# A change to a kernel

A Trainium2 kernel in raw Bass. Each change is traced through the code before it is run; then its result is given, and at the end why.

## The inputs

From the reference program:

~~~python
D_MODEL = 1024
BATCH = 1
SEQ = 1024
DEPTH = 2
DEC_BATCH = 8
DEC_SEQ = 1
PAST_LEN = 8192
PAGE_SIZE = 128
F32 = jnp.float32
MLA_HEADS = 8
MLA_Q_LORA = 384
MLA_KV_LORA = 256
MLA_NOPE = 64
MLA_ROPE = 32
MLA_V = 64
MLA_KV_DIM = MLA_KV_LORA + MLA_ROPE
MLA_Q_BLOCK = 128
ROPE_BASE = 10000.0
GLA_HEADS = 4
GLA_DK = 64
GLA_DV = 128
GLA_GATE_RANK = 16
GLA_TAU = 16.0
GLA_CHUNK = 64
DIL_PAIRS = ((128, 1), (512, 4), (2048, 16))
DIL_GROUPS = 3
DIL_HPG = 8
DIL_HD = 64
D_FF = -(-8 * D_MODEL // (3 * 256)) * 256
N_EVEN = (DEPTH + 1) // 2
N_ODD = DEPTH // 2
DN_ALPHA = (2.0 * DEPTH) ** 0.25
DN_BETA = (8.0 * DEPTH) ** -0.25
SPLIT_A = (MLA_Q_LORA, MLA_KV_DIM, GLA_HEADS * GLA_DK, GLA_HEADS * GLA_DK, GLA_HEADS * GLA_DV, GLA_GATE_RANK, GLA_HEADS * GLA_DV)
IN_A = MLA_Q_LORA + MLA_KV_DIM + 2 * GLA_HEADS * GLA_DK + 2 * GLA_HEADS * GLA_DV + GLA_GATE_RANK
MIX_A = MLA_HEADS * MLA_V + GLA_HEADS * GLA_DV
IN_C = 3 * DIL_GROUPS * DIL_HPG * DIL_HD
~~~

The reference program's inputs, by name, type and shape:

~~~text
x_prompt: float32 [1, 1024, 1024]
x_sample: float32 [8, 1, 1024]
cache_mla: float32 [1, 640, 128, 288]
state_gla: float32 [1, 8, 4, 64, 128]
cache_dil_w128: float32 [1, 8, 128, 2, 8, 64]
cache_dil_w512: float32 [1, 8, 512, 2, 8, 64]
cache_dil_w2048: float32 [1, 8, 2048, 2, 8, 64]
page_table: int32 [8, 64]
w_in_a: float32 [1, 1024, 2224]
mla_q_norm: float32 [1, 384]
mla_w_uq: float32 [1, 384, 768]
mla_kv_norm: float32 [1, 256]
mla_w_uk: float32 [1, 256, 8, 64]
mla_w_uv: float32 [1, 256, 8, 64]
gla_w_gate2: float32 [1, 16, 256]
gla_b_gate: float32 [1, 256]
gla_norm: float32 [1, 128]
w_out_a: float32 [1, 1024, 1024]
w_in_c: float32 [1, 1024, 4608]
w_out_c: float32 [1, 512, 1024]
ffn_w_in: float32 [2, 1024, 5632]
ffn_w_out: float32 [2, 2816, 1024]
ln_g: float32 [2, 2, 1024]
ln_b: float32 [2, 2, 1024]
~~~

## The kernel

This version passes the check below. Parts that the changes do not touch are left out, as marked.

~~~python
from contextlib import ExitStack
import numpy as np
import concourse.bass as bass
from concourse import mybir
from concourse.alu_op_type import AluOpType as ALU
F32 = mybir.dt.float32
I32 = mybir.dt.int32
ACT = mybir.ActivationFunctionType
AX = mybir.AxisListType
RMAX = bass.bass_isa.ReduceOp.max
P = 128
D, SEQ, DEC = 1024, 1024, 8
T = SEQ + DEC
KD = D // P
NCH, C = 3, T // 3
NT = SEQ // P
QL, KVL, ROPE, NOPE, VH, NH = 384, 256, 32, 64, 64, 8
# ... lines 18 to 32 left out
T_GR, T_GQ, T_GK, T_CQ, T_CKV, T_MISC, N_A = 0, 4, 6, 8, 11, 13, 14
SLOT = KF * P
A_X = 0
A_RING = A_X + KD * T
A_CONST = A_RING + 2 * SLOT
CONST_SIZE = 4900
A_SW = A_CONST + CONST_SIZE
SW_SIZE = 2 * 512 + NH * KVL + 2 * 512 + 256
A_PB = A_SW + SW_SIZE
A_GV = A_PB + N_A * T
A_TMP = A_GV + (NT + 1) * 512
A_END = 53200
A_TOP = A_PB + 4 * T
A_L = A_CONST + CONST_SIZE
def build(nc, io):
    ctx = ExitStack()
    with ctx:
        arena = ctx.enter_context(nc.sbuf_tensor("arena", [P, A_END], F32))
# ... lines 51 to 53 left out
        ps = ctx.enter_context(nc.psum_tensor("ps", [P, 8, 512], F32))
        def sem(name):
            return ctx.enter_context(nc.semaphore(name))
        def at(off, *dims):
            n = int(np.prod(dims))
            v = arena[:, off:off + n]
            if len(dims) == 2:
                v = v.rearrange("p (a b) -> p a b", a=dims[0])
            elif len(dims) == 3:
                v = v.rearrange("p (a b c) -> p a b c", a=dims[0], b=dims[1])
            return v
        X = at(A_X, KD, T)
        slot = [at(A_RING + u * SLOT, SLOT) for u in range(2)]
        o = A_CONST
        ident = at(o, P); o += P
        ones = at(o, P); o += P
# ... lines 70 to 90 left out
        w_uv = at(o, 2, 512); o += 1024
        w_g2 = at(o, 256)
        PB = at(A_PB, N_A, T)
        GV = at(A_GV, NT + 1, 512)
        loaded = [sem("w_loaded0"), sem("w_loaded1")]
        w_used = sem("w_used")
        const_in = sem("const_in")
        x_in = [sem(f"x_in{c}") for c in range(NCH)]
        ready = [sem("tile_ready0"), sem("tile_ready1")]
        free = [sem("tile_free0"), sem("tile_free1")]
        ffn_ready, ffn_gate, ffn_free = sem("ffn_ready"), sem("ffn_gate"), sem("ffn_free")
        out_done = sem("out_done")
        scratch = io["scratch"]
        consts_in = [(arena[:, A_CONST:A_CONST + 3552], io["main"]), (par[:, 0:91], io["par"]),
                     (bias64.rearrange("p g k -> p (g k)"), io["b64"]), (arena[:, A_SW:A_SW + SW_SIZE], io["sw"]),
                     ]
        N_CONST = len(consts_in)
        phase = {e: sem("phase_" + e) for e in ("pe", "act", "dve")}
        link_sem = {e: sem("link_" + e) for e in ("pe", "act", "dve", "pool")}
        link_n = {"pe": 0, "act": 0, "dve": 0, "pool": 0}
        def link(e, eng, ins):
            link_n[e] += 1
            ins.then_inc(link_sem[e], 1)
            eng.wait_ge(link_sem[e], link_n[e])
        def enter(eng, k):
            for e in phase:
                eng.wait_ge(phase[e], k)
        def leave(e, eng, last=None):
            if last is not None:
                link(e, eng, last)
            eng.sem_inc(phase[e], 1)
        def chunk(c):
            return slice(c * C, (c + 1) * C)
# ... lines 124 to 135 stand in the diff
                    sp.wait_ge(s, v)
                    sp.dma_start(slot[u][:, 0:kt * P],
                                 dram[bass.ds(first + 2 * i + u, 1)].rearrange("o p n -> (o p) n")).then_inc(loaded[u], 16)
        def tiles_used(tb):
            return lambda u, i: (ready[u], 3 * (tb // 2) + 3 * i)
        def normed(n):
            return lambda pe, c: pe.wait_ge(ln_out, (n * NCH + c + 1) * KD)
        def pe_tiles(pe, lb, tb, n, kt, rhs, chunk_in=None):
            with pe.Fori(0, n // 2) as i:
                for u in range(2):
                    w = w_tiles(u, kt)
                    pe.wait_ge(loaded[u], 16 * i + 16 * (lb // 2 + 1))
                    for c in range(NCH):
                        pe.wait_ge(free[u], 3 * i + 3 * (tb // 2) + c + 1)
                        if chunk_in is not None and u == 0:
                            chunk_in(pe, c)
                        for k in range(kt):
                            mm = pe.matmul(ps[:, 3 * u + c, 0:C], w[:, k, :], rhs(k)[:, chunk(c)],
                                           start=(k == 0), stop=(k == kt - 1))
                        mm.then_inc(ready[u], 1)
        def act_copy_tiles(act, tb, n, dst):
            with act.Fori(0, n // 2) as i:
                for c in range(NCH):
                    act.wait_ge(ready[0], 3 * i + 3 * (tb // 2) + c + 1)
                    act.copy(dst[:, bass.ds(2 * T * i + c * C, C)], ps[:, c, 0:C]).then_inc(free[0], 1)
        def dve_copy_tiles(dve, tb, n, dst):
            with dve.Fori(0, n // 2) as i:
                for c in range(NCH):
                    dve.wait_ge(ready[1], 3 * i + 3 * (tb // 2) + c + 1)
                    dve.tensor_copy(dst[:, bass.ds(2 * T * i + T + c * C, C)], ps[:, 3 + c, 0:C]).then_inc(free[1], 1)
        def dve_residual_tiles(dve, tb, n):
            flat = arena[:, A_X:A_X + KD * T]
            with dve.Fori(0, n // 2) as i:
# ... lines 169 to 175 left out
        def pe_rows(pe, lb, rb, tokens):
            n = 0
            for half in range(2):
                pe.wait_ge(loaded[half], 16 * (lb // 2 + 1))
                w = slot[half][:, 0:KD * 256].rearrange("p (k n) -> p k n", k=KD)
                for tt in range(NT + 1):
# ... lines 182 to 185 left out
                    for k in range(KD):
                        mm = pe.matmul(ps[0:m, 6 + n % 2, 0:256], X[:, k, sl], w[:, k, :],
                                       start=(k == 0), stop=(k == KD - 1))
# ... lines 189 to 197 left out
        ROWS = 2 * (NT + 1)
        def sp_rows(sp, dram, prev):
            for half in range(2):
                for s, v in prev(half):
                    sp.wait_ge(s, v)
                sp.dma_start(slot[half][:, 0:KD * 256], dram[half]).then_inc(loaded[half], 16)
        def rows_used(rb):
            return lambda u: [(tok_ready, rb + (u + 1) * (NT + 1))]
        ln_sum, ln_cen, ln_sqr, ln_var, ln_rstd, ln_scl, ln_out = (
            sem(x) for x in ("ln_sum", "ln_cen", "ln_sqr", "ln_var", "ln_rstd", "ln_scl", "ln_out"))
        LN_SQ = [at(A_L + q * KD * C, KD, C) for q in range(2)]
        LN_R = [at(A_L + 2 * KD * C + q * C, C) for q in range(2)]
        def pe_ln(pe, n):
            for c in range(NCH):
                for k in range(KD):
                    mm = pe.matmul(ps[:, c, 0:C], ones[:, :], X[:, k, chunk(c)], start=(k == 0), stop=(k == KD - 1))
                mm.then_inc(ln_sum, 1)
            for c in range(NCH):
                pe.wait_ge(ln_sqr, 3 * n + c + 1)
                for k in range(KD):
                    mm = pe.matmul(ps[:, 3 + c, 0:C], ones[:, :], LN_SQ[c % 2][:, k, :],
                                   start=(k == 0), stop=(k == KD - 1))
                mm.then_inc(ln_var, 1)
            leave("pe", pe, None)
        def dve_ln(dve, n):
            for c in range(NCH):
                dve.wait_ge(ln_sum, 3 * n + c + 1)
                dve.scalar_tensor_tensor(out=X[:, :, chunk(c)], in0=ps[:, c, 0:C][:, None, :].to_broadcast([P, KD, C]),
                                         scalar=-1.0 / D, in1=X[:, :, chunk(c)], op0=ALU.mult,
                                         op1=ALU.add).then_inc(ln_cen, 1)
            for c in range(NCH):
                dve.wait_ge(ln_cen, 3 * n + c + 1)
                dve.wait_ge(ln_rstd, 3 * n + c + 1)
                dve.tensor_tensor(X[:, :, chunk(c)], X[:, :, chunk(c)],
                                  LN_R[c % 2][:, None, :].to_broadcast([P, KD, C]), ALU.mult).then_inc(ln_scl, 1)
            leave("dve", dve, None)
        def act_ln(act, n, l, s):
            def scale_shift(c):
                act.wait_ge(ln_scl, 3 * n + c + 1)
                for k in range(KD):
# ... lines 238 to 249 left out
            act.wait_ge(ln_out, (n + 1) * NCH * KD)
# ... lines 251 to 253 left out
        def pe_ffn_in(pe, lb, fb, chunk_in):
            with pe.Fori(0, KF // 2) as i:
                for u in range(2):
                    w = slot[u][:, 0:2 * KD * P].rearrange("p (g k n) -> p g k n", g=2, k=KD)
                    pe.wait_ge(loaded[u], 16 * i + 16 * (lb // 2 + 1))
                    for c in range(NCH):
# ... lines 260 to 262 left out
                        for g in range(2):
                            for k in range(KD):
                                mm = pe.matmul(ps[:, 2 * c + g, 0:C], w[:, g, k, :], X[:, k, chunk(c)],
                                               start=(k == 0), stop=(k == KD - 1))
# ... lines 267 to 294 left out
        def pe_rms(pe):
            pe.wait_ge(rms_sq, 1)
            for s, (t0, n, _, _) in enumerate(RMS):
                for c in range(NCH):
                    for k in range(n):
                        mm = pe.matmul(ps[:, 3 * s + c, 0:C], ones[:, :], RSQ[:, t0 - T_CQ + k, chunk(c)],
# ... lines 301 to 320 left out
        gq, gk = PB[:, T_GQ:T_GQ + 2, :], PB[:, T_GK:T_GK + 2, :]
# ... lines 322 to 327 left out
        def pe_gate(pe):
# ... lines 329 to 332 left out
            pe_rows(pe, LB_V, 0, lambda tt: slice(tt * P, tt * P + (P if tt < NT else DEC)))
# ... lines 334 to 349 left out
        def dve_gate(dve):
# ... lines 351 to 364 left out
            for pr in range(2):
                for n in range(NT):
                    s = slice(n * CHUNK, (n + 1) * CHUNK)
                    ins = dve.tensor_tensor_scan(TT[:, pr, s], ones[:, :], CUM[:, pr, s], 0.0, ALU.mult, ALU.add)
# ... lines 369 to 391 left out
            values(ROWS - taken[0])
            dve.wait_ge(tok_free, ROWS)
# ... lines 394 to 397 left out
        def pe_gla(pe):
            for u, (n, pr) in enumerate(GLU):
                s = slice(n * CHUNK, (n + 1) * CHUNK)
# ... lines 401 to 404 left out
                pe.transpose(ps[:, b + 3, 0:P], gk[:, pr, s], ident[:, :]).then_inc(g_kt, 1)
                if u >= 2:
                    pe.wait_ge(g_atc, u - 1)
                for hh in range(2):
                    r = slice(64 * hh, 64 * hh + 64)
# ... lines 410 to 425 left out
        def act_gla(act):
            for u, (n, pr) in enumerate(GLU):
# ... lines 428 to 430 left out
                act.copy(KT2[pr], ps[:, 4 * pr + 3, 0:P]).then_inc(g_ktc, 1)
                act.wait_ge(g_o, u + 1)
                act.wait_ge(g_st, u + 1)
                act.copy(GV[:, n, 2 * pr * P:2 * pr * P + 2 * P], ps[:, 4 * pr + 2, 0:2 * P]).then_inc(g_oc, 1)
            act.wait_ge(g_oc, len(GLU))
            leave("act", act)
        def dve_gla(dve):
            for u, (n, pr) in enumerate(GLU):
# ... lines 439 to 446 left out
                for hh in range(2):
                    r = slice(64 * hh, 64 * hh + 64)
# ... lines 449 to 458 left out
        def sp_gla_states(sp, k):
            enter(sp, k)
            for pr in range(2):
                for hh in range(2):
                    r = slice(64 * hh, 64 * hh + 64)
                    sp.dma_start(io["gla_p"][0, 0, 2 * pr + hh], ST2[pr][r, hh, :]).then_inc(out_done, 16)
            for pr in range(2):
                for hh in range(2):
                    sp.dma_start(SG[64 * hh:64 * hh + 64, :, pr, :],
                                 io["state"][0, :, 2 * pr + hh].rearrange("b k v -> k b v")).then_inc(state_in, 16)
        def sp_gla_decode_out(sp, k):
            enter(sp, k)
            for pr in range(2):
                for hh in range(2):
                    sp.dma_start(io["gla_s"][0, :, 2 * pr + hh].rearrange("b k v -> k b v"),
                                 SG[64 * hh:64 * hh + 64, :, pr, :]).then_inc(out_done, 16)
        def pe_gla_decode(pe):
            for pr in range(2):
                mm = pe.transpose(ps[0:DEC, 0, pr * P:pr * P + P], gk[:, pr, SEQ:T], ident[:, :])
# ... lines 478 to 487 left out
            for pr in range(2):
                for hh in range(2):
                    r = slice(64 * hh, 64 * hh + 64)
# ... lines 491 to 496 left out
        def dve_gla_decode(dve):
# ... lines 498 to 502 left out
            for b in range(DEC):
                for pr in range(2):
                    u = 2 * b + pr
                    dve.wait_ge(gs_st, u + 1)
                    for hh in range(2):
                        r = slice(64 * hh, 64 * hh + 64)
# ... lines 509 to 533 left out
        def pe_gnorm(pe):
            for n in range(NT + 1):
# ... lines 536 to 538 left out
                pe.matmul(ps[:, n % 8, 0:width(n)], ones[:, :], GSQ[:, n, 0:width(n)], start=True,
# ... lines 540 to 554 left out
        W_UQ = at(A_RING, 3, 1024)
# ... lines 556 to 579 left out
        def act_q(act):
            for h in range(NH):
                for c in range(NCH):
                    act.wait_ge(q_ps, 3 * h + c + 1)
                    act.copy(QH[0:64, h, chunk(c)], ps[0:64, 3 + c, 0:C]).then_inc(q_act, 1)
# ... lines 585 to 607 left out
        def pe_cache_rows(pe):
            for tt in range(NT + 1):
                m = P if tt < NT else DEC
                s = slice(tt * P, tt * P + m)
# ... lines 612 to 614 left out
                for k in range(2):
                    pe.transpose(ps[0:m, b, k * P:k * P + P], PB[:, T_CKV + k, s], ident[:, :])
                pe.transpose(ps[0:m, b, KVL:KVD], PB[64:96, T_MISC, s], ident[64:96, 64:96]).then_inc(r_ps, 1)
# ... lines 618 to 624 left out
            for ct in range(3):
                mm = pe.transpose(ps[0:96, 3, ct * DEC:(ct + 1) * DEC], newrow[0:DEC, ct * 96:(ct + 1) * 96],
                                  ident[0:DEC, 0:DEC])
            mm.then_inc(d_ps, 1)
            leave("pe", pe)
        def act_cache_rows(act):
            leave("act", act)
        def dve_cache_rows(dve):
            for tt in range(NT + 1):
                m = P if tt < NT else DEC
                dve.wait_ge(r_ps, tt + 1)
                if 2 <= tt < NT:
                    dve.wait_ge(row_out[tt % 2], 16 * (tt // 2))
                dst = KVROW[tt % 2] if tt < NT else newrow[0:DEC, :]
                dve.tensor_copy(dst, ps[0:m, tt % 2, 0:KVD]).then_inc(r_cp, 1)
            dve.wait_ge(d_ps, 1)
            for ct in range(3):
                m = 96 if ct < 2 else 64
                src = ps[0:m, 2, ct * 64:(ct + 1) * 64].rearrange("p (h b) -> p b h", h=NH)
                dve.tensor_copy(qdec[0:m, ct, :, :], src)
            dve.tensor_copy(qdec[64:96, 2, :, :], QH[64:96, :, SEQ:T].rearrange("p h b -> p b h"))
            dve.wait_ge(d_ps, 2)
            leave("dve", dve, dve.tensor_copy(newT[0:96, :, :], ps[0:96, 3, 0:3 * DEC].rearrange("p (c b) -> p c b", c=3)))
        def sp_cache_rows(sp):
            for tt in range(NT):
                sp.wait_ge(r_cp, tt + 1)
                sp.dma_start(io["mla_p"][0, 0, tt * P:(tt + 1) * P, :], KVROW[tt % 2]).then_inc(row_out[tt % 2], 16)
            sp.wait_ge(r_cp, NT + 1)
            sp.dma_start(io["mla_s"].rearrange("a b c d -> (a b c) d"), newrow[0:DEC, :]).then_inc(out_done, 16)
        V = at(A_GV, NT + 1, 512)
        o = A_TMP + NH * T
        KH = [at(o + q * SEQ, SEQ) for q in range(2)]; o += 2 * SEQ
# ... lines 657 to 665 stand in the diff
        QORDER = [i for q in range(NT // 2) for i in (q, NT - 1 - q)]
        MU = [(h, i) for h in range(NH) for i in QORDER]
        def pe_mla(pe):
            for tt in range(NT):
                if tt >= 2:
                    pe.wait_ge(v_cp, tt - 1)
                for k in range(2):
                    mm = pe.matmul(ps[:, 6 + tt % 2, :], PB[:, T_CKV + k, tt * P:(tt + 1) * P], w_uv[:, k, :],
                                   start=(k == 0), stop=(k == 1))
                mm.then_inc(v_ps, 1)
            def keys(h):
                if h >= 2:
                    pe.wait_ge(m_tc, NT * (h - 1))
                for c in range(2):
                    for k in range(2):
                        mm = pe.matmul(ps[0:64, 4 + c, :], w_uk[:, k, h * 64:h * 64 + 64],
                                       PB[:, T_CKV + k, c * 512:(c + 1) * 512], start=(k == 0), stop=(k == 1))
                mm.then_inc(kh_ps, 1)
            def scores(u):
                h, i = MU[u]
                if u % NT == 0:
                    pe.wait_ge(kh_cp, h + 1)
                if h < 2 and u % NT == 0:
                    pe.wait_ge(kh_pe, 2)
                if u >= 2:
                    pe.wait_ge(m_mask, u - 1)
                nk = (i + 1) * P
                for c in range(0, nk, 512):
                    w = min(512, nk - c)
                    mm = pe.matmul(ps[:, 2 * (u % 2) + c // 512, 0:w], QH[0:96, h, i * P:(i + 1) * P],
                                   KH[h % 2][0:96, c:c + w], start=True, stop=True)
                mm.then_inc(m_s, 1)
            def turn(u):
                h, i = MU[u]
                pe.wait_ge(m_p, u + 1)
                if u % NT == 0:
                    pe.wait_ge(kh_cp, h + 2 if h + 1 < NH else h + 1)
                if u:
                    pe.wait_ge(m_tc, u)
                for j in range(i + 1):
                    mm = pe.transpose(ps[:, 4 + j // 4, (j % 4) * P:(j % 4) * P + P], SP_[u % 2][:, j * P:(j + 1) * P],
                                      ident[:, :])
# ... lines 708 to 722 stand in the diff
                    scores(0)
                    pe.wait_ge(kh_cp, 1)
                    keys(1)
                if u + 1 < len(MU):
                    scores(u + 1)
                turn(u)
                if u:
                    values(u - 1)
# ... lines 731 to 752 stand in the diff
                               bias=m_neg[:, u % 2:u % 2 + 1], scale=MLA_SCALE,
                               accum_out=m_sum[:, u % 2:u % 2 + 1]).then_inc(m_p, 1)
                if u >= 2:
# ... lines 756 to 764 stand in the diff
            for q in range(2):
                dve.tensor_copy(KH[q][64:96, :], PB[64:96, T_MISC, 0:SEQ]).then_inc(kh_pe, 1)
            for tt in range(NT):
                dve.wait_ge(v_ps, tt + 1)
                dve.tensor_copy(V[:, tt, :], ps[:, 6 + tt % 2, :]).then_inc(v_cp, 1)
            def keys(h):
                dve.wait_ge(kh_ps, h + 1)
                dve.tensor_copy(KH[h % 2][0:64, :].rearrange("p (c t) -> p c t", c=2), ps[0:64, 4:6, :]).then_inc(kh_cp, 1)
            def mask(u):
                h, i = MU[u]
                nk = (i + 1) * P
                dve.wait_ge(m_s, u + 1)
                if u >= 2:
                    dve.wait_ge(m_t, u - 1)
                    dve.wait_ge(m_p, u - 1)
                pv = ps[:, 2 * (u % 2):2 * (u % 2) + 2, :].rearrange("p a b -> p (a b)")[:, 0:nk]
                dve.tensor_tensor_reduce(SP_[u % 2][:, 0:nk], pv, causal[:, SEQ - nk:SEQ], 1.0, NEG, ALU.add, ALU.max,
                                         m_max[:, u % 2:u % 2 + 1]).then_inc(m_mask, 1)
                dve.wait_ge(m_mask, u + 1)
                dve.tensor_scalar(m_neg[:, u % 2:u % 2 + 1], m_max[:, u % 2:u % 2 + 1], -MLA_SCALE, None,
                                  ALU.mult).then_inc(m_ng, 1)
            def finish(u):
                h, i = MU[u]
# ... lines 788 to 800 stand in the diff
            for u, (h, i) in enumerate(MU):
                if u + 1 < len(MU):
                    mask(u + 1)
# ... lines 804 to 814 stand in the diff
        assert o <= A_END - 4 * T, o
        DP = at(A_SW, 4 * 4 * P)
        PTD_ = at(A_SW + 2048, 16, 4, NH)
        o = A_SW + 2048 + 512
        QCUR = at(o, 3, NH); o += 3 * NH
        DM, DNEG, DL = at(o, 1), at(o + 1, 1), at(o + 2, 1); o += 4
        MST, LST = at(o, DEC), at(o + DEC, DEC); o += 2 * DEC
        CW, CM_, CN, CL, CX = (at(o + q * 32, 32) for q in range(5)); o += 160
        CWT = at(o, DEC); o += DEC
        assert o <= A_SW + 3072, o
        OB = at(A_CONST + 2 * P + SEQ + P, DEC, KVL)
        CROW = at(A_TOP, P)
        SELW, WNX = at(A_TOP + P, DEC, NH), at(A_TOP + 2 * P, DEC, NH)
        page_in = [sem(f"page_in{g}") for g in range(NG)]
        page_used, ptab_in, pidx_ok = sem("page_used"), sem("ptab_in"), sem("pidx_ok")
        t_ps = [sem("t_ps0"), sem("t_ps1")]
        t_cp = [sem("t_cp0"), sem("t_cp1")]
        t_sc, q_cur, d_m1, d_neg, d_p, pt_ps, pt_cp, d_oc, d_st = (
            sem(x) for x in ("t_sc", "q_cur", "d_m1", "d_neg", "d_p", "pt_ps", "pt_cp", "d_oc", "d_st"))
        x_ps, x_cp, x_act = sem("x_ps"), sem("x_cp"), sem("x_act")
        def sp_pages(sp, k):
            enter(sp, k)
            sp.dma_start(ptab, io["ptab"]).then_inc(ptab_in, 16)
            sp.dma_start(piece, io["piece"]).then_inc(ptab_in, 16)
        def pool_gather(pool, b):
            for g in range(NG):
                if b:
                    pool.wait_ge(page_used, NG * (b - 1) + g + 1)
                pool.indirect_dma_start(
                    KV[:, g * GP:(g + 1) * GP, :].rearrange("p t c -> p (t c)"), None, cache_rows,
                    bass.IndirectOffsetOnAxis(ap=pidx[:, b, g:g + 1], axis=0)).then_inc(page_in[g], 16)
        cache_rows = io["cache"][0].rearrange("n (q t) c -> (n q) (t c)", t=GP)
        def pe_pages(pe):
            with pe.Fori(0, DEC) as b:
                pe.wait_ge(d_oc, b + 1)
                pe.wait_ge(q_cur, b + 1)
                def turn(p):
# ... lines 852 to 854 left out
                    for c in range(3):
                        mm = pe.transpose(ps[0:96, 4 + p % 4, c * P:c * P + P], KV[:, p, c * 96:c * 96 + 96], ident[:, :])
# ... lines 857 to 873 left out
                for r in range(4):
                    pe.wait_ge(pt_cp, 4 * b + r + 1)
                    for q in range(4):
                        mm = pe.transpose(ps[:, 4 + r % 2, q * P:q * P + P], DP[:, (4 * r + q) * P:(4 * r + q + 1) * P],
                                          ident[:, :])
# ... lines 879 to 892 left out
            pe.transpose(ps[0:DEC, 1, 0:P], MST, ident[:, :])
            pe.transpose(ps[0:DEC, 1, P:2 * P], LST, ident[:, :]).then_inc(x_ps, 1)
            pe.wait_ge(x_cp, 1)
            pe.transpose(ps[:, 2, 0:DEC], CROW[0:DEC, :], ident[0:DEC, 0:DEC]).then_inc(x_ps, 1)
# ... lines 897 to 911 left out
        def copy_pages(eng, b, q, copy):
            for p in range(q, PAGES, 2):
                eng.wait_ge(t_ps[q], 32 * b + p // 2 + 1)
                eng.wait_ge(t_sc, 16 * b + p // 4 + 1)
                copy(KVT[p // 4 % 2][0:96, p % 4, :], ps[0:96, 4 + p % 4, 0:3 * P]).then_inc(t_cp[q], 1)
        def act_pages(act):
            act.sem_inc(t_cp[0], 2)
            act.sem_inc(t_sc, 2)
            with act.Fori(0, DEC) as b:
                copy_pages(act, b, 0, act.copy)
# ... lines 922 to 930 left out
        def dve_pages(dve):
# ... lines 932 to 973 left out
            link("dve", dve, dve.reciprocal(l, l))
# ... lines 975 to 995 left out
        def dve_mo_decode(dve):
            for q in range(2):
                r = slice(64 * q, 64 * q + 64)
                ins = dve.tensor_copy(MO[r, :, SEQ:T], ps[r, q, 0:4 * DEC].rearrange("p (f b) -> p f b", f=4))
            leave("dve", dve, ins)
        def mix_a(k):
            return MO[:, k, :] if k < 4 else PB[:, k - 4, :]
# ... lines 1003 to 1017 left out
        def block_slice(g, blk):
            if blk == NT:
                return slice(SEQ, T)
# ... lines 1021 to 1023 left out
            return slice(s, s + (P - 1) * d + 1, d)
# ... lines 1025 to 1027 left out
        KEEP = tuple(min(w, SEQ) for w, _ in DILS)
        def kept(g, blk):
            d = BLK_STRIDE[g]
            nb, r = divmod(blk, d)
            first = nb * P * d + r - (SEQ - KEEP[g])
            return None if first < 0 else (first, d)
# ... lines 1034 to 1039 left out
        def pe_key_rows(pe, g):
            base = kept_blocks(g) + 2 * g
            for n, (blk, f0, m) in enumerate(key_units(g)):
                if base + n >= 2:
                    pe.wait_ge(k_cp, base + n - 1)
                for f in range(4):
                    mm = pe.transpose(ps[0:m, (base + n) % 2, f * P:(f + 1) * P], QK[:, f0 + f, block_slice(g, blk)],
                                      ident[:, :])
# ... lines 1048 to 1066 left out
        def sp_key_rows(sp, g, k):
            base, stored = kept_blocks(g) + 2 * g, kept_blocks(g)
            for n, blk in enumerate(kept_list(g)):
                first, d = kept(g, blk)
                rows = io["dil_p"][g][0, 0, first:first + (P - 1) * d + 1:d]
# ... lines 1072 to 1075 left out
            rows = io["dil_s"][g][0, :, 0]
# ... lines 1077 to 1086 left out
        NU = 2 * NT
        def units(g):
            return [(blk, hq, 2 * P if blk >= BLK_STRIDE[g] else P) for blk in range(NT) for hq in range(2)]
        def pe_dil(pe, g):
            U, base = units(g), g * NU
            def scores(u):
# ... lines 1093 to 1095 left out
                for j in range(4):
                    h = 4 * hq + j
                    r = slice(64 * (h % 2), 64 * (h % 2) + 64)
# ... lines 1099 to 1105 left out
            def turn(u):
# ... lines 1107 to 1110 left out
                for j in range(4):
                    for side in range(nk // P):
                        mm = pe.transpose(ps[:, 4 + j // 2, (j % 2) * 2 * P + side * P:(j % 2) * 2 * P + side * P + P],
                                          DS[u % 2][:, j, side * P:side * P + P], ident[:, :])
                mm.then_inc(a_t, 1)
            def values(u):
                blk, hq, nk = U[u]
                pe.wait_ge(a_tc, base + u + 1)
                if base + u >= 2:
                    pe.wait_ge(a_oc, base + u - 1)
                for j in range(4):
                    h = 4 * hq + j
                    for side in range(nk // P):
                        kb = blk if side == nk // P - 1 else blk - BLK_STRIDE[g]
                        mm = pe.matmul(ps[:, 6 + u % 2, j * 64:j * 64 + 64], DPT[u % 2][:, j, side * P:side * P + P],
                                       VB[:, kb, h * 64:h * 64 + 64], start=(side == 0), stop=(side == nk // P - 1))
                mm.then_inc(a_o, 1)
            scores(0)
            for u in range(NU):
                if u + 1 < NU:
                    scores(u + 1)
                turn(u)
                if u:
                    values(u - 1)
            values(NU - 1)
            leave("pe", pe)
        def act_dil(act, g):
            U, base = units(g), g * NU
            def output(u):
                blk, hq, nk = U[u]
                act.wait_ge(a_o, base + u + 1)
                act.copy(OG[blk % 2][:, hq * 256:hq * 256 + 256], ps[:, 6 + u % 2, 0:256]).then_inc(a_oc, 1)
            for u, (blk, hq, nk) in enumerate(U):
                act.wait_ge(a_ng, base + u + 1)
                if hq == 0 and (g or blk >= 2):
                    act.wait_ge(og_out[blk % 2], 16 * (4 * g + blk // 2))
                for j in range(4):
# ... lines 1148 to 1156 stand in the diff
        def dve_dil(dve, g):
            U, base = units(g), g * NU
            dve.wait_ge(bias_in, 16 * (g + 1))
            def mask(u):
                blk, hq, nk = U[u]
                dve.wait_ge(a_s, base + u + 1)
                if base + u >= 2:
                    dve.wait_ge(a_t, base + u - 1)
                if hq == 0 and (g or blk >= 2):
                    dve.wait_ge(og_out[blk % 2], 16 * (4 * g + blk // 2))
                for a in range(2):
                    dve.tensor_tensor(DS[u % 2][:, a::2, 0:nk],
                                      ps[:, 2 * (u % 2) + a, :].rearrange("p (b k) -> p b k", k=2 * P)[:, :, 0:nk],
                                      BIAS[:, 4 * hq + a:4 * hq + 4:2, 2 * P - nk:2 * P], ALU.add).then_inc(a_add, 1)
                dve.wait_ge(a_add, 2 * (base + u + 1))
                mx = OG[blk % 2][:, 512 + 4 * hq:512 + 4 * hq + 4]
                link("dve", dve, dve.tensor_reduce(mx, DS[u % 2][:, :, 0:nk], AX.X, ALU.max))
                dve.tensor_scalar(DMX[:, u % 2, :], mx, -DIL_SCALE, None, ALU.mult).then_inc(a_ng, 1)
            def turned(u):
                blk, hq, nk = U[u]
                dve.wait_ge(a_t, base + u + 1)
                if base + u >= 2:
                    dve.wait_ge(a_o, base + u - 1)
                src = ps[:, 4:6, :].rearrange("p a (b k) -> p (a b) k", k=2 * P)[:, :, 0:nk]
                dve.tensor_copy(DPT[u % 2][:, :, 0:nk], src).then_inc(a_tc, 1)
            mask(0)
            for u in range(NU):
                if u + 1 < NU:
                    mask(u + 1)
                turned(u)
            dve.wait_ge(a_tc, base + NU)
            leave("dve", dve)
        def sp_dil(sp, g):
            base, d = g * NU, BLK_STRIDE[g]
# ... lines 1191 to 1215 left out
        def dve_combine(dve):
            for tt in range(NT):
# ... lines 1218 to 1227 left out
                link("dve", dve, dve.reciprocal(CD, CD))
# ... lines 1229 to 1238 left out
        def act_combine(act):
            def out(tt):
                act.wait_ge(c_t, tt + 1)
                act.copy(MX[:, :, tt * P:(tt + 1) * P], ps[:, tt % 2, :].rearrange("p (f t) -> p f t", f=4)).then_inc(c_tc, 1)
# ... lines 1243 to 1250 left out
        def pe_combine(pe):
            for n in range(2):
                pe_decode_queries(pe, n)
            for tt in range(NT):
# ... lines 1255 to 1257 left out
                for f in range(4):
                    mm = pe.transpose(ps[:, tt % 2, f * P:(f + 1) * P], CO[tt % 2][:, f * P:(f + 1) * P], ident[:, :])
# ... lines 1260 to 1266 left out
        VC0 = [slot[u][:, KD * P // 2:KD * P // 2 + 4 * 512].rearrange("p (b c) -> p b c", b=4) for u in range(2)]
# ... lines 1268 to 1283 left out
        def cached(g, kv):
            return io["dil_c"][g][0, :, ::DILS[g][1], kv].rearrange("b t h e -> t b (h e)")
# ... lines 1286 to 1318 left out
        def dve_dil_decode(dve):
# ... lines 1320 to 1331 left out
            link("dve", dve, dve.reciprocal(SIV[0:BH], SSM[0:BH]))
# ... lines 1333 to 1342 left out
            for f in range(4):
                for q in range(2):
                    r = slice(64 * q, 64 * q + 64)
# ... lines 1346 to 1353 left out
        def pe_dil_decode(pe):
# ... lines 1355 to 1357 left out
            for g in range(3):
                mm = pe.transpose(ps[0:BH, 0, g * P:(g + 1) * P], SC[:, g, :], ident[:, :])
            mm.then_inc(e_t, 1)
            pe.wait_ge(e_pn, 1)
            for g in range(3):
                pe.transpose(ps[:, 1, g * BH:(g + 1) * BH], STX[0:BH, g, 0:P], ident[0:BH, 0:BH])
                mm = pe.transpose(ps[0:DEC, 2, g * BH:(g + 1) * BH], DG[0:BH, g, :], ident[0:BH, 0:BH])
# ... lines 1365 to 1379 left out
            for half in range(2):
                for f in range(4):
                    mm = pe.transpose(ps[:, half, f * P:(f + 1) * P], OE[:, half, f * P:(f + 1) * P], ident[:, :])
# ... lines 1383 to 1387 left out
        def pe_store(pe):
            for tt in range(NT + 1):
# ... lines 1390 to 1393 left out
                for k in range(KD):
                    mm = pe.transpose(ps[0:m, 2 * (tt % 2) + k // 4, (k % 4) * P:(k % 4) * P + P],
                                      X[:, k, tt * P:tt * P + m], ident[:, :])
# ... lines 1397 to 1405 left out
        def sp_store(sp):
            for tt in range(NT + 1):
                sp.wait_ge(y_cp, tt + 1)
                dst = io["y_p"][0, tt * P:(tt + 1) * P, :] if tt < NT else io["y_s"].rearrange("a b c -> (a b) c")
# ... lines 1410 to 1418 left out
        TB_A, TB_OUTA, TB_FO0 = 0, N_A, N_A + 8
        TB_G = [TB_FO0 + 8 + 8 * g for g in range(3)]
        TB_OUTC, TB_FO1 = TB_G[2] + 8, TB_G[2] + 16
# ... lines 1422 to 1425 left out
        LB_OUTC = LB_G[2] + 10
        LB_FI1 = LB_OUTC + 8
        LB_FO1 = LB_FI1 + KF
        FB = [0, 3 * KF]
        def all_free(eng, tb):
            for u in range(2):
                eng.wait_ge(free[u], 3 + 3 * (tb // 2))
        block = ctx.enter_context(nc.Block())
        @block.sync
        def _(sp):
            def rest_of_x(u):
                if u == 0:
                    for c in range(1, NCH):
                        sp.dma_start(X[:, :, chunk(c)], io["x"][:, :, chunk(c)]).then_inc(x_in[c], 16)
                else:
                    for dst, src in consts_in:
                        sp.dma_start(dst, src).then_inc(const_in, 16)
            sp.dma_start(X[:, :, chunk(0)], io["x"][:, :, chunk(0)]).then_inc(x_in[0], 16)
            sp_tiles(sp, io["w_a"], 0, N_A, KD, lambda u: [], tiles_used(TB_A), rest_of_x)
            sp_rows(sp, io["w_gv"], lambda u: [tiles_used(TB_A)(u, N_A // 2)])
            sp.wait_ge(tok_ready, ROWS)
            sp.dma_start(W_UQ, io["w_uq"]).then_inc(uq_in, 16)
            sp_gla_states(sp, 4)
            sp_gla_decode_out(sp, 5)
            enter(sp, 7)
            sp_cache_rows(sp)
            sp_pages(sp, 9)
            sp_tiles(sp, io["w_out_a"], 0, 8, KD, rows_used(0), tiles_used(TB_OUTA))
            def layer_ffn(l, tb_before, n_before):
                sp_tiles(sp, io["w_fi"], KF * l, KF, 2 * KD, lambda u: [tiles_used(tb_before)(u, n_before // 2)],
                         lambda u, i: (ffn_ready, FB[l] + 6 * i + 3 * u - 3))
                sp_tiles(sp, io["w_fo"], 8 * l, 8, KF, lambda u: [(ffn_ready, FB[l] + 3 * KF - 3 + 3 * u)],
# ... lines 1458 to 1466 stand in the diff
                enter(sp, 17 + 3 * g)
                sp_key_rows(sp, g, 18 + 3 * g)
                if g == 1:
# ... lines 1470 to 1478 stand in the diff
        def _(pe):
            pe_tiles(pe, LB_A, TB_A, N_A, KD, lambda k: X[:, k, :], lambda pe, c: pe.wait_ge(x_in[c], 16))
            pe.wait_ge(const_in, 16 * N_CONST)
            leave("pe", pe)
            for k, f in enumerate((pe_rms, pe_gate, pe_gla, pe_gla_decode, pe_gnorm, pe_q, pe_cache_rows, pe_mla, pe_pages)):
                if f is pe_q:
                    pe.wait_ge(gn_r, NT + 1)
                else:
                    enter(pe, k + 1)
                f(pe)
            enter(pe, 10)
            leave("pe", pe)
            enter(pe, 11)
            pe_tiles(pe, LB_OUTA, TB_OUTA, 8, KD, mix_a)
            leave("pe", pe)
            enter(pe, 12)
            pe_ln(pe, 0)
            def layer_ffn(l, k):
                pe_ffn_in(pe, (LB_FI0, LB_FI1)[l], FB[l], normed(2 * l))
                leave("pe", pe)
                enter(pe, k + 1)
                pe_tiles(pe, (LB_FO0, LB_FO1)[l], (TB_FO0, TB_FO1)[l], 8, KF, lambda k: H[:, k, :])
                leave("pe", pe)
                enter(pe, k + 2)
                pe_ln(pe, 2 * l + 1)
            layer_ffn(0, 13)
            for g in range(3):
                pe_tiles(pe, LB_G[g], TB_G[g], 8, KD, lambda k: X[:, k, :], None if g else normed(1))
                pe_rows(pe, LB_G[g] + 8, ROWS * (g + 1), lambda blk: block_slice(g, blk))
                leave("pe", pe)
                enter(pe, 17 + 3 * g)
                pe_key_rows(pe, g)
                enter(pe, 18 + 3 * g)
# ... lines 1512 to 1517 left out
            pe_tiles(pe, LB_OUTC, TB_OUTC, 8, 4, lambda k: MX[:, k, :])
# ... lines 1519 to 1524 left out
        def _(act):
            act.sem_inc(free[0], 3)
            act_copy_tiles(act, TB_A, N_A, arena[:, A_PB:A_PB + N_A * T])
# ... lines 1528 to 1548 left out
            for g in range(3):
                enter(act, 16 + 3 * g)
                act_copy_tiles(act, TB_G[g], 8, arena[:, A_L:A_L + 8 * T])
                act.wait_ge(free[0], 3 + 3 * (TB_G[g] // 2 + 4))
# ... lines 1553 to 1567 left out
        def _(dve):
            dve.sem_inc(free[1], 3)
            dve.sem_inc(ffn_free, 3)
            dve_copy_tiles(dve, TB_A, N_A, arena[:, A_PB:A_PB + N_A * T])
# ... lines 1572 to 1583 left out
            def layer_ffn(l, k):
# ... lines 1585 to 1589 left out
                tb = (TB_FO0, TB_FO1)[l]
# ... lines 1591 to 1596 left out
            for g in range(3):
# ... lines 1598 to 1600 left out
                dve_copy_tiles(dve, TB_G[g], 8, arena[:, A_L:A_L + 8 * T])
                dve_rows(dve, ROWS * (g + 1), VB)
                dve.wait_ge(free[1], 3 + 3 * (TB_G[g] // 2 + 4))
                dve.wait_ge(tok_free, ROWS * (g + 2))
# ... lines 1605 to 1617 left out
            dve_residual_tiles(dve, TB_OUTC, 8)
            all_free(dve, TB_OUTC + 8)
# ... lines 1620 to 1629 left out
def shape_constants():
# ... lines 1631 to 1649 left out
    main = np.concatenate([np.eye(P, dtype=f), np.ones((P, P), f), causal, tri, cosr, sinr,
# ... lines 1651 to 1673 left out
def pack_rows(w):
    return w.reshape(KD, P, 2, 256).transpose(2, 1, 0, 3).reshape(2, P, -1)
def kernel(**inp):
# ... lines 1677 to 1705 left out
    arrays = {
        "x": x.reshape(T, KD, P).transpose(2, 1, 0),
# ... lines 1708 to 1711 left out
        "w_qk": np.concatenate([pack(np.concatenate([w_c[:, 0, g], w_c[:, 1, g]], axis=1)) for g in range(3)]),
        "w_v": np.stack([pack_rows(np.ascontiguousarray(w_c[:, 2, g])) for g in range(3)]),
        "w_out_c": pack(a["w_out_c"][0]),
# ... lines 1715 to 1719 left out
    io = {k[3:]: nc.dram_tensor(k, v.shape, mybir.dt.from_np(v.dtype), kind="ExternalInput").ap() for k, v in arrays.items()}
    io["dil_c"] = [io[f"c{g}"] for g in range(3)]
# ... lines 1722 to 1725 left out
    for name, shape in outs:
        io[name] = nc.dram_tensor("out_" + name, shape, F32, kind="ExternalOutput").ap()
    io["dil_p"], io["dil_s"] = [io[f"dp{g}"] for g in range(3)], [io[f"ds{g}"] for g in range(3)]
    io["scratch"] = {
        "o": nc.dram_tensor("scratch_o", (3, SEQ, 512 + 2 * NH), F32, kind="Internal").ap(),
        "q": nc.dram_tensor("scratch_q", (3, DEC, 512), F32, kind="Internal").ap(),
        "k": nc.dram_tensor("scratch_k", (3, DEC, 512), F32, kind="Internal").ap(),
    }
    build(nc, io)
    r = run_bass_kernel_spmd(nc, [arrays], core_ids=[0])
    return tuple(r.results[0]["out_" + name] for name, _ in outs)
~~~

## The check

Each version is built for the chip and then run in the instruction-level simulator with its race detector on. The run must end, and the outputs must be finite and agree with the reference within bounds. A version can fail by a data race, a semaphore race, a deadlock, NaN or inf, wrong values, a read of memory that it has not written, or a refusal by the build. The simulator fills memory that was never written with NaN and refuses most reads of bytes that still belong to an earlier tile.

## Change 1, to the kernel above

~~~diff
--- before.py
+++ after.py
@@ -124,12 +124,16 @@
         def w_tiles(u, kt):
             return slot[u][:, 0:kt * P].rearrange("p (k n) -> p k n", k=kt)
         def sp_tiles(sp, dram, first, n, kt, prev, own, between=None):
+            sp_first_tiles(sp, dram, first, kt, prev, between)
+            sp_next_tiles(sp, dram, first, n, kt, own)
+        def sp_first_tiles(sp, dram, first, kt, prev, between=None):
             for u in range(2):
                 for s, v in prev(u):
                     sp.wait_ge(s, v)
                 sp.dma_start(slot[u][:, 0:kt * P], dram[first + u]).then_inc(loaded[u], 16)
                 if between is not None:
                     between(u)
+        def sp_next_tiles(sp, dram, first, n, kt, own):
             with sp.Fori(1, n // 2) as i:
                 for u in range(2):
                     s, v = own(u, i)
@@ -657,9 +661,11 @@
         assert o <= A_END
         SP_ = [at(A_PB + T_CQ * T + q * SEQ, SEQ) for q in range(2)]
         PT = at(A_PB + T_CQ * T + 2 * SEQ, SEQ)
-        O = at(A_PB + T_GQ * T, NT, 512)
+        MOT = at(A_PB + T_GQ * T, 4, SEQ)
+        RS = at(A_RING, 2, SEQ)
+        DIAG = [at(A_RING + 2 * SEQ + q * P, P) for q in range(2)]
         o = A_CONST + CONST_SIZE - 64
-        m_max, m_neg, m_sum, m_inv = (at(o + 2 * q, 2) for q in range(4))
+        m_max, m_neg, m_sum = (at(o + 2 * q, 2) for q in range(3))
         v_ps, v_cp, kh_ps, kh_cp, kh_pe = (sem(x) for x in ("v_ps", "v_cp", "kh_ps", "kh_cp", "kh_pe"))
         m_s, m_mask, m_p, m_t, m_tc, m_o, m_oc = (
             sem(x) for x in ("m_s", "m_mask", "m_p", "m_t", "m_tc", "m_o", "m_oc"))
@@ -708,15 +714,17 @@
                 mm.then_inc(m_t, 1)
             def values(u):
                 h, i = MU[u]
+                r = slice(64 * (h % 2), 64 * (h % 2) + 64)
                 pe.wait_ge(m_tc, u + 1)
                 if u == 0:
                     pe.wait_ge(v_cp, NT)
                 if u >= 2:
                     pe.wait_ge(m_oc, u - 1)
                 for j in range(i + 1):
-                    mm = pe.matmul(ps[:, 6 + u % 2, 0:64], PT[:, j * P:(j + 1) * P], V[:, j, h * 64:h * 64 + 64],
-                                   start=(j == 0), stop=(j == i))
-                mm.then_inc(m_o, 1)
+                    pe.matmul(ps[r, 6 + u % 2, 0:P], V[:, j, h * 64:h * 64 + 64], PT[:, j * P:(j + 1) * P],
+                              start=(j == 0), stop=(j == i))
+                pe.wait_ge(m_dg, u + 1)
+                pe.matmul(ps[r, 6 + u % 2, P:2 * P], ones[:, 0:64], DIAG[u % 2], start=True, stop=True).then_inc(m_o, 1)
             keys(0)
             for u, (h, i) in enumerate(MU):
                 if u == 0:
@@ -731,22 +739,18 @@
                 if u % NT == NT - 1 and h + 2 < NH:
                     keys(h + 2)
             values(len(MU) - 1)
-            pe.wait_ge(m_oc, len(MU))
-            for tt in range(NT):
-                if tt >= 4:
-                    pe.wait_ge(mo_c, tt - 3)
-                for f in range(4):
-                    mm = pe.transpose(ps[:, tt % 4, f * P:(f + 1) * P], O[:, tt, f * P:(f + 1) * P], ident[:, :])
-                mm.then_inc(mo_t, 1)
             leave("pe", pe)
-        mo_t, mo_c = sem("mo_t"), sem("mo_c")
+        mo_c = sem("mo_c")
         MO = at(A_END - 4 * T, 4, T)
         def act_mla(act):
             def output(u):
                 h, i = MU[u]
+                r, s = slice(64 * (h % 2), 64 * (h % 2) + 64), slice(i * P, (i + 1) * P)
                 act.wait_ge(m_o, u + 1)
-                act.wait_ge(m_iv, u + 1)
-                act.mul(O[:, i, h * 64:h * 64 + 64], ps[:, 6 + u % 2, 0:64], m_inv[:, u % 2:u % 2 + 1]).then_inc(m_oc, 1)
+                if u % (2 * NT) == 0 and h >= 4:
+                    act.wait_ge(mo_c, h // 2 - 1)
+                act.copy(MOT[r, h // 2, s], ps[r, 6 + u % 2, 0:P])
+                act.copy(RS[r, h // 2 % 2, s], ps[r, 6 + u % 2, P:2 * P]).then_inc(m_oc, 1)
             for u, (h, i) in enumerate(MU):
                 act.wait_ge(m_ng, u + 1)
                 act.activation(SP_[u % 2][:, 0:(i + 1) * P], SP_[u % 2][:, 0:(i + 1) * P], ACT.Exp,
@@ -756,9 +760,9 @@
                     output(u - 2)
             output(len(MU) - 2)
             output(len(MU) - 1)
-            act.wait_ge(m_oc, len(MU))
-            leave("act", act)
-        m_ng, m_iv = sem("m_ng"), sem("m_iv")
+            act.wait_ge(mo_c, 2)
+            leave("act", act, act.copy(MO[:, 0:2, 0:SEQ], MOT[:, 0:2, :]))
+        m_ng, m_dg = sem("m_ng"), sem("m_dg")
         def dve_mla(dve):
             for q in range(2):
                 dve.wait_ge(row_out[q], 16 * (NT // 2))
@@ -788,13 +792,17 @@
                 nk = (i + 1) * P
                 dve.wait_ge(m_p, u + 1)
                 if u >= 2:
-                    dve.wait_ge(m_oc, u - 1)
-                dve.reciprocal(m_inv[:, u % 2:u % 2 + 1], m_sum[:, u % 2:u % 2 + 1]).then_inc(m_iv, 1)
+                    dve.wait_ge(m_o, u - 1)
+                dve.tensor_scalar(DIAG[u % 2], ident[:, :], m_sum[:, u % 2:u % 2 + 1], None, ALU.mult).then_inc(m_dg, 1)
                 dve.wait_ge(m_t, u + 1)
                 if u >= 1:
                     dve.wait_ge(m_o, u)
                 pv = ps[:, 4:6, :].rearrange("p a b -> p (a b)")[:, 0:nk]
                 dve.tensor_copy(PT[:, 0:nk], pv).then_inc(m_tc, 1)
+            def divide(pr):
+                dve.wait_ge(m_oc, 2 * NT * (pr + 1))
+                link("dve", dve, dve.reciprocal(RS[:, pr % 2, :], RS[:, pr % 2, :]))
+                dve.tensor_tensor(MOT[:, pr, :], MOT[:, pr, :], RS[:, pr % 2, :], ALU.mult).then_inc(mo_c, 1)
             keys(0)
             mask(0)
             keys(1)
@@ -804,11 +812,11 @@
                 finish(u)
                 if u % NT == NT - 1 and h + 2 < NH:
                     keys(h + 2)
-            for tt in range(NT):
-                dve.wait_ge(mo_t, tt + 1)
-                dve.tensor_copy(MO[:, :, tt * P:(tt + 1) * P], ps[:, tt % 4, :].rearrange("p (f t) -> p f t", f=4)).then_inc(mo_c, 1)
-            dve.wait_ge(mo_c, NT)
-            leave("dve", dve)
+                if u % (2 * NT) == 2 and h:
+                    divide(h // 2 - 1)
+            divide(NH // 2 - 1)
+            dve.wait_ge(mo_c, NH // 2)
+            leave("dve", dve, dve.tensor_copy(MO[:, 2:4, 0:SEQ], MOT[:, 2:4, :]))
         KV = at(A_TOP, PAGES, KVD)
         o = A_TOP + PAGES * KVD
         KVT = [at(o + q * 12 * P, 4, 3 * P) for q in range(2)]; o += 24 * P
@@ -1148,9 +1156,8 @@
                     h = 4 * hq + j
                     act.activation(DS[u % 2][:, j, 0:nk], DS[u % 2][:, j, 0:nk], ACT.Exp, bias=DMX[:, u % 2, j:j + 1],
                                    scale=DIL_SCALE, accum_out=OG[blk % 2][:, 512 + NH + h:512 + NH + h + 1]).then_inc(a_p, 1)
-                if u >= 2:
-                    output(u - 2)
-            output(NU - 2)
+                if u:
+                    output(u - 1)
             output(NU - 1)
             act.wait_ge(a_oc, base + NU)
             leave("act", act)
@@ -1458,9 +1465,9 @@
                          tiles_used((TB_FO0, TB_FO1)[l]))
             layer_ffn(0, TB_OUTA, 8)
             for g in range(3):
-                before = [tiles_used(TB_FO0)(u, 4) for u in range(2)] if g == 0 else None
-                sp_tiles(sp, io["w_qk"], 8 * g, 8, KD, (lambda u: [before[u]]) if g == 0 else rows_used(ROWS * g),
-                         tiles_used(TB_G[g]))
+                if g == 0:
+                    sp_first_tiles(sp, io["w_qk"], 0, KD, lambda u: [tiles_used(TB_FO0)(u, 4)])
+                sp_next_tiles(sp, io["w_qk"], 8 * g, 8, KD, tiles_used(TB_G[g]))
                 sp_rows(sp, io["w_v"][g], lambda u: [tiles_used(TB_G[g])(u, 4)])
                 enter(sp, 16 + 3 * g)
                 sp.dma_start(BIAS, io["bias"][g]).then_inc(bias_in, 16)
@@ -1470,9 +1477,13 @@
                     sp_dil_prefetch(sp)
                 elif g == 2:
                     sp_dil_prefetch_values(sp)
+                if g < 2:
+                    sp_first_tiles(sp, io["w_qk"], 8 * g + 8, KD, rows_used(ROWS * (g + 1)))
+                else:
+                    sp_first_tiles(sp, io["w_out_c"], 0, 4, rows_used(ROWS * 3))
                 sp_dil(sp, g)
             sp_combine(sp, 25)
-            sp_tiles(sp, io["w_out_c"], 0, 8, 4, rows_used(ROWS * 3), tiles_used(TB_OUTC))
+            sp_next_tiles(sp, io["w_out_c"], 0, 8, 4, tiles_used(TB_OUTC))
             layer_ffn(1, TB_OUTC, 8)
             sp_store(sp)
         @block.tensor
~~~

### Trace

1. Inventory, in diff order.
 - `sp_tiles` is split into `sp_first_tiles` and `sp_next_tiles`.
 - MLA buffers: `O` becomes `MOT` (4 x SEQ at tile T_GQ). `RS` (2 x SEQ) and `DIAG` (2 x 128) are new in the ring, and `m_inv` goes.
 - `values`: operands swapped, output on `ps[r, 6 + u % 2, 0:P]`, plus a sum matmul into columns P:2P that waits on `m_dg`.
 - The PE transposes, `mo_t` and PE's final `m_oc` wait go.
 - `act_mla`: `output` copies into `MOT` and `RS`, and the end writes `MO[:, 0:2]`.
 - `dve_mla`: `DIAG` replaces the reciprocal, `divide` is added, and the end writes `MO[:, 2:4]`.
 - `act_dil`: output lags by one unit instead of two.
 - SP: the first tiles of the next weights move ahead of `sp_dil`.

2. Split of `sp_tiles`. The two halves run back to back inside `sp_tiles`, with `between` passed on. The w_a call is therefore the same sequence, and `Fori(1, n // 2)` still starts at tile 2.

3. Addresses. D_FF is 2816, so KF = 22 and SLOT = 2816. A_RING = 8256, A_CONST = 13888, A_PB = 18788 + 4352 = 23140. `MOT` starts at 23140 + 4128 = 27268 and ends at 31364; `SP_` starts at 23140 + 8256 = 31396. `RS` takes ring offsets 0..2048 and `DIAG` 2048..2304, inside slot 0. `W_UQ` shares those bytes, but it is read in `pe_q` and `pe_cache_rows` enters at phase 7 before MLA at 8. Does w_out_a arrive during MLA? `sp_pages(sp, 9)` enters phase 9 first, and that load is issued after it. Further tenants of the ring in left-out lines cannot be seen.

4. Values of the new matmuls. `V[:, j, h*64..]` is [keys, 64] and `PT` block j is [keys, queries], so the product is [64, 128 queries]. Head h lands on partitions 64*(h%2) of feature block h//2, which is the layout the old transposes gave. The sum matmul gives column q = the sum over p of `DIAG[p, q]` = `m_sum[q]` on 64 partitions. Output partitions start at 0 or 64, which are legal column tiles. Its `start=True` follows the stop of the first group in that bank. By the Trainium skill on PSUM, `first_mm` clears bits and not data, so columns 0:P keep their values.

5. `m_sum` and `DIAG` reuse. Can the activation of u+2 overwrite `m_sum[u%2]` before `DIAG` of u reads it? That activation waits `m_ng >= u+3`, incremented by `mask(u+2)`, which DVE issues after `finish(u)`; closed. `DIAG[u%2]` is rewritten after `m_o >= u-1`, which includes `values(u-2)`, its last reader.

6. PSUM banks 6 and 7. `act.copy(MOT...)` has no increment; the following `RS` copy carries `m_oc`. Is the first copy covered? The Trainium skill on PSUM calls the ScalarE queue strict FIFO, though it does not say outright that completion follows. A same-engine pair with only the last one signalling appears too in `dve_cache_rows`, where the `qdec` copies rely on the `leave` of `newT`. The two activations stream in sequence, so the later increment is taken to cover both. PE then waits `m_oc >= u-1` before reusing the bank, and `divide` waits it too.

7. Deadlock trips in MLA. `finish(0)` needs `m_p` 1, makes `DIAG`, then needs `m_t` 1 from `turn(0)`. PE runs scores(1), turn(0), scores(2), turn(1), values(0). `values(0)` needs `m_tc` 1 and `m_dg` 1, both from `finish(0)`. At u = 18 DVE calls `divide(0)`, needing `m_oc` 16, i.e. output(15). ACT reaches that after activation 17, and PE reaches values(15) after turn(16). All of these depend on DVE work already issued. At u = 34 and 50 the same holds with 32 and 48. The tail `divide(3)` needs 64, which ACT supplies without new DVE work.

8. `RS` reuse. Pair 2 writes slot 0 from output(32), which waits `mo_c >= 1`, that is `divide(0)`. Output(48), h = 6, waits `mo_c >= 2`. Pair 1 uses slot 1 fresh. Each slot receives 16 outputs covering 8 blocks and both halves, so the reciprocal reads no unwritten element. The reciprocal is linked before the multiply.

9. Early writes to `MO`. `MO` is 49072..53200. `KH[0]` starts at 42196 + 8256 = 50452, and the preceding NH*T block is evidently QH's, so `MO[:, 0:2]` lands on the last heads and a key buffer. Waiting only `mo_c >= 2` looks too early. But ACT issues this copy after `output(len(MU) - 1)`, whose `act.wait_ge(m_o, u + 1)` demands 64: PE has finished every score by then. DVE's half follows `divide(3)` and `m_oc` 64. ACT reads pairs 0 and 1 only (`mo_c` 2); DVE reads 2 and 3 after `mo_c` 4. Both final copies are linked before the phase increments, so the pages that overlay `MOT` at A_TOP come later.

10. Waits removed with PE's tail. The old `m_oc` wait on PE guarded transposes of `O` that no longer exist. PE leaves earlier, but `enter` at 9 needs ACT and DVE as well. The old `m_iv` wait in `output` is subsumed by `m_o`, which follows `m_dg`.

11. `act_dil`. After activation u ACT waits for `values(u-1)`. PE does scores(u+1), turn(u), values(u-1); turn(u) depends on activation u, already issued, and `values(u-1)` needs `a_tc` from turned(u-1) and `a_oc >= base + u - 2`, from output(u-3). Nothing there needs activation u+1. Outputs run 0..14 in the loop and 15 after it. For `OG`, block reuse waits on `og_out` before the first activation of a block, and outputs come earlier than before. The first lines of `scores` and `turn` are left out.

12. SP prefetch. Group 1 used `rows_used(18)` and now uses `ROWS * (0 + 1)` = 18; group 2 has 36; w_out_c has 54. Per-slot load order is unchanged, so `loaded` targets hold. Tokens of group g were produced before key rows, so the wait cannot block `sp_dil`. Do the new tiles strike `VC0`, at 512..2560 of each slot? With kt = 4 the w_out_c tile covers 0:512 exactly. The 1024-wide w_qk tiles load only at g = 0 and 1, before the values prefetch at g = 2. Whether left-out attention or combine buffers occupy slot columns 0:512 is not shown; `VC0` starting at 512 suggests that prefix is left for the tile.

13. Weighing. No printed line gives a fault. The riskiest new access is ACT's copy into `MO[:, 0:2]` over QH and KH, closed by `act.wait_ge(m_o, u + 1)` in the last `output`. Residual risk lies in unseen tenants of the ring. The forecast is that the version will pass.

Verdict before the run: it passes the check (chance of passing: 85 in 100).

### Result

The version passed the check.

## Why change 1 passed

A near version failed with a data race:

~~~text
RaceCondition: Single-core race (core 0)
READ(arena) without proper synchronization with prior op WRITE(arena) which is Activation instruction #173, but this READ is only synchronized with Activation instructions through #172.
Prior Instruction I-6820 : ACT TensorCopy wait:S[m_o]>=18 out=[dt.float32@arena_set+51000:[[53200, 64], [1, 128]]] in=[dt.float32@ps_set+3584:[[4096, 64], [1, 128]]] 
[cut]
~~~

From that version to this one:

~~~diff
--- before.py
+++ after.py
@@ -662,6 +662,7 @@
         SP_ = [at(A_PB + T_CQ * T + q * SEQ, SEQ) for q in range(2)]
         PT = at(A_PB + T_CQ * T + 2 * SEQ, SEQ)
-        RS = at(A_PB + T_GQ * T, 2, SEQ)
-        DIAG = [at(A_PB + T_GQ * T + 2 * SEQ + q * P, P) for q in range(2)]
+        MOT = at(A_PB + T_GQ * T, 4, SEQ)
+        RS = at(A_RING, 2, SEQ)
+        DIAG = [at(A_RING + 2 * SEQ + q * P, P) for q in range(2)]
         o = A_CONST + CONST_SIZE - 64
         m_max, m_neg, m_sum = (at(o + 2 * q, 2) for q in range(3))
@@ -749,5 +750,5 @@
                 if u % (2 * NT) == 0 and h >= 4:
                     act.wait_ge(mo_c, h // 2 - 1)
-                act.copy(MO[r, h // 2, s], ps[r, 6 + u % 2, 0:P])
+                act.copy(MOT[r, h // 2, s], ps[r, 6 + u % 2, 0:P])
                 act.copy(RS[r, h // 2 % 2, s], ps[r, 6 + u % 2, P:2 * P]).then_inc(m_oc, 1)
             for u, (h, i) in enumerate(MU):
@@ -760,6 +761,6 @@
             output(len(MU) - 2)
             output(len(MU) - 1)
-            act.wait_ge(m_oc, len(MU))
-            leave("act", act)
+            act.wait_ge(mo_c, 2)
+            leave("act", act, act.copy(MO[:, 0:2, 0:SEQ], MOT[:, 0:2, :]))
         m_ng, m_dg = sem("m_ng"), sem("m_dg")
         def dve_mla(dve):
@@ -802,5 +803,5 @@
                 dve.wait_ge(m_oc, 2 * NT * (pr + 1))
                 link("dve", dve, dve.reciprocal(RS[:, pr % 2, :], RS[:, pr % 2, :]))
-                dve.tensor_tensor(MO[:, pr, 0:SEQ], MO[:, pr, 0:SEQ], RS[:, pr % 2, :], ALU.mult).then_inc(mo_c, 1)
+                dve.tensor_tensor(MOT[:, pr, :], MOT[:, pr, :], RS[:, pr % 2, :], ALU.mult).then_inc(mo_c, 1)
             keys(0)
             mask(0)
@@ -816,5 +817,5 @@
             divide(NH // 2 - 1)
             dve.wait_ge(mo_c, NH // 2)
-            leave("dve", dve)
+            leave("dve", dve, dve.tensor_copy(MO[:, 2:4, 0:SEQ], MOT[:, 2:4, :]))
         KV = at(A_TOP, PAGES, KVD)
         o = A_TOP + PAGES * KVD
~~~

The riskiest point is where the transposed head outputs rest while attention still runs. `MO = at(A_END - 4 * T, 4, T)` covers 49072 to 53200, while `KH[0]` starts at 50452 and `KH[1]` ends at 52500.

The near version had `act.copy(MO[r, h // 2, s], ...)`. Its message shows that copy at 51000, 128 wide, on 64 partitions, waiting `m_o` 18. That is unit 17: head 2, block 7, since 49072 + 1032 + 896 = 51000. These columns are 548 to 676 of `KH[0]`, which holds head 2's keys. The reading instruction is cut. It is likely a PE score matmul such as `scores(21)`, with 768 keys. It is issued after `turn(19)`, whose `m_p` wait covers the activation before the copy but not the copy.

`MOT = at(A_PB + T_GQ * T, 4, SEQ)` removes the overlap: it ends at 31364, below `SP_` at 31396, and `RS` and `DIAG` move to the ring. `MO` is written only at the end. ACT copies after `act.wait_ge(m_o, u + 1)` reached 64, and DVE after `dve.wait_ge(m_oc, 2 * NT * (pr + 1))` reached 64, so every score matmul has finished reading `QH` and `KH`.

The rule comes from the code's addresses and from the message: a write must be ordered with other engines' reads of those bytes.

The trace in hindsight. The forecast was right. Step 9 decided it: it found that `MO` lies over `KH` and closed the final copies with `m_o` 64. Step 3's addresses for `MOT` recount correctly.

One wording is false. Step 12 says the w_qk tiles "load only at g = 0 and 1"; that holds for the prefetched first pair, while `sp_next_tiles(sp, io["w_qk"], 8 * g, ...)` also loads at g = 2, still before `sp_dil_prefetch_values`.

Steps 3, 11 and 12 rested partly on left-out lines about ring tenants, the heads of `scores` and `turn`, and the prefetch buffers. Step 6 took the second copy's `m_oc` to cover the first. In the simulator the pass settles these; it proves nothing about the chip.

To carry over. When a result is written straight into its final buffer instead of being copied there at the end, compute that buffer's address range against operands still being read. Then check that the first write waits for their last reader.
